# A change to a kernel

A Trainium2 kernel in raw Bass. Each change is traced through the code before it is run; then its result is given, and at the end why.

## The inputs

From the reference program:

~~~python
D_MODEL = 1024
BATCH = 1
SEQ = 256
DEPTH = 2
MEM_LEN = 256
CONV_CH = D_MODEL // 4
CONV_WIDTH = 31
CONV_PAD = (CONV_WIDTH - 1) // 2
DIFF_HEADS = 4
DIFF_W = D_MODEL // 2
DIFF_DV = DIFF_W // DIFF_HEADS
DIFF_DH = DIFF_DV // 2
DIFF_QK_W = DIFF_HEADS * 2 * DIFF_DH
MEM_HEADS = 4
MEM_W = D_MODEL // 4
MEM_DH = MEM_W // MEM_HEADS
MIX_W = CONV_CH + DIFF_W + MEM_W
IN_W = 2 * CONV_CH + 2 * DIFF_QK_W + DIFF_W + MEM_W
D_FF = 4 * D_MODEL
N_BUCKETS = 32
MAX_DISTANCE = 128
Q_BLOCK = 128
ALPHA = (2.0 * DEPTH) ** 0.25
BETA = (8.0 * DEPTH) ** -0.25
LN_EPS = 1e-5
DEPTH_2 = 1
CHUNK = 64
EPS = 1e-6
ATTN_HEADS = 16
HEAD_DIM = 64
Q_RANK = 256
KV_RANK = 128
IDX_HEADS = 16
IDX_DIM = 64
TOPK_MAX = 256
NUM_BUCKETS = 32
D_INNER = 2 * D_MODEL
SSD_HEADDIM = 64
SSD_HEADS = D_INNER // SSD_HEADDIM
SSD_GROUPS = 8
D_STATE = 128
CONV_W = 4
CONV_DIM = D_INNER + 2 * SSD_GROUPS * D_STATE
D_FF_2 = -(-8 * D_MODEL // (3 * 256)) * 256
IN_COLS = int(sum(IN_SIZES))
def setup_inputs(seed=0):
    out = dict(first_inputs(seed))
    for name, value in second_inputs(seed + 1).items():
        if name != "x":
            out[name + "_2"] = value
    return out
def setup_inputs(seed=0):
    import zlib
    import numpy as np
    out = dict(_drawn_inputs(seed))
    spreads = {}
    factors = {'conv_b': 7.12,
     'conv_ln_g': 8.0,
     'conv_ln_b': 8.0,
     'lambda_q1': 3.715,
     'lambda_k1': 3.048,
     'lambda_q2': 4.105,
     'lambda_k2': 4.213,
     'diff_norm_g': 8.0,
     'post_norm_mix_2': 3.797,
     'pre_norm_ffn_2': 2.833,
     'post_norm_ffn_2': 4.113,
     'q_norm_2': 5.859,
     'kv_norm_2': 8.0,
     'rel_bias_2': 4.253,
     'kidx_norm_2': 6.589,
     'conv_b_2': 8.0,
     'd_skip_2': 3.568,
     'ssd_norm_2': 4.002}
    for name, (base, spread) in spreads.items():
        noise = np.random.default_rng([zlib.crc32(name.encode()), seed]).standard_normal(out[name].shape)
        drawn = base * np.exp(spread * noise) if base else spread * noise
        out[name] = __import__('jax').numpy.asarray(drawn.astype(out[name].dtype))
    for name, factor in factors.items():
        out[name] = (out[name] * factor).astype(out[name].dtype)
    return out
~~~

## The kernel

This version passes the check below. Parts that the changes do not touch are left out, as marked.

~~~python
from contextlib import ExitStack
import numpy as np
import concourse.bass as bass
from concourse import mybir
ALU = mybir.AluOpType
ACT = mybir.ActivationFunctionType
F32 = mybir.dt.float32
I32 = mybir.dt.int32
X = mybir.AxisListType.X
P = 128
T = 256
TT = T // P
D = 1024
DC = D // P
DEPTH = 2
# ... lines 16 to 20 left out
LN_EPS = 1e-5
RMS_EPS = 1e-6
RING = 3
ACCS = 4
# ... lines 25 to 35 left out
LAYER_ROWS = {"b_in": (0, 18), "conv_b": (18, 2), "conv_ln_g": (20, 2), "conv_ln_b": (22, 2), "b_out": (24, 8),
              "ln1_g": (32, 8), "ln1_b": (40, 8), "ln2_g": (48, 8), "ln2_b": (56, 8), "diff_norm_g": (64, 1),
              "conv_w": (65, 62)}
SHARED_ROWS = {"emb_ln_g": (0, 8), "emb_ln_b": (8, 8), "ada_b_2": (16, 48), "pre_norm_mix_2": (64, 8),
# ... lines 40 to 54 left out
SSD_HEADS = 32
# ... lines 56 to 80 left out
    before = 16 * DEPTH * LAYER_UNITS // RING
    return before + 16 * sum(len(BLOCK_UNITS[m]) for m in range(n % RING, n + 1, RING))
class Steps:
# ... lines 84 to 89 left out
        self.before, self.layer, self.n = self.n, layer, self.n
# ... lines 91 to 93 left out
    def mark(self, ins):
        self.n += 1
        ins.then_inc(self.semaphore, 1)
    def sync(self, back=0):
        self.engine.wait_ge(self.semaphore, self.layer * self.per_layer + self.n - back)
    def link(self, ins):
        self.mark(ins)
        self.sync()
def build(nc, a, out, stop=None):
    with ExitStack() as ctx:
# ... lines 104 to 108 left out
        ident = sb("ident", [P, P])
        sumcol = sb("sumcol", [P, 1])
        ones = sb("ones", [P, 4, P])
        pcol = sb("pcol", [P, 5, P])
# ... lines 113 to 139 left out
        lo = sb("lo", [P, 1])
# ... lines 141 to 145 left out
        posk = sb("posk", [P, 64], I32)
        posq = hid[:, 30, :].bitcast(I32)
        post = sb("post", [P, TT], I32)
        posqf = sb("posqf", [P, T])
        thr = sb("thr", [P, 64])
        postf = sb("postf", [P, TT])
        adm = sb("adm", [P, TT, T])
        per_head = sb("per_head", [P, 3, SSD_HEADS])
        expa = sb("expa", [P, SSD_HEADS])
        dskip = sb("dskip", [P, 16])
# ... lines 156 to 188 left out
        silc = sb("silc", [P, 2, DC])
# ... lines 190 to 192 left out
        prow = small[:, 0:3, :].rearrange("p a (b c) -> p (a b) c", c=P)
# ... lines 194 to 198 left out
        bn = sb("bn", [P, TT, 2, 6])
        mv = sb("mv", [P, TT, 2])
        rs0 = sb("rs0", [P, TT])
        xtok = hid[:, 0:8, :].rearrange("p a b -> p (a b)").rearrange("p (t d) -> p t d", t=TT)
        mtok = hid[:, 8:16, :].rearrange("p a b -> p (a b)").rearrange("p (t d) -> p t d", t=TT)
# ... lines 204 to 209 left out
        consts_in, x_in, mem_in, small_in, bias_out, bias_in = map(sem, (
# ... lines 211 to 213 left out
        filled = sem("filled")
        drained = sem("drained")
        act_seq, dve_seq = sem("act_seq"), sem("dve_seq")
        silc_exp = sem("silc_exp")
        ada_summed, ada_full, ada_back = sem("ada_summed"), sem("ada_full"), sem("ada_back")
        xnorm, xnorm_exp = sem("xnorm"), sem("xnorm_exp")
        le_ready, zeroed = sem("le_ready"), sem("zeroed")
# ... lines 221 to 228 left out
        h_ready, xtok_ready = sem("h_ready"), sem("xtok_ready")
# ... lines 230 to 235 left out
        pos_in, consts2_in, adm_ready = sem("pos_in"), sem("consts2_in"), sem("adm_ready")
# ... lines 237 to 239 left out
        pre_used, silu_done = sem("pre_used"), sem("silu_done")
        dt_sum, dt_exp, dt_log, da_ready = map(sem, ("dt_sum", "dt_exp", "dt_log", "da_ready"))
        cb_full, cb_free, ab_full, d_ready, dexp_ready, m_ready = map(sem, (
            "cb_full", "cb_free", "ab_full", "d_ready", "dexp_ready", "m_ready"))
        gate_used, ys_ready, zy_ready, zsq_ready, gy_ready, mix2_ready = map(sem, (
            "gate_used", "ys_ready", "zy_ready", "zsq_ready", "gy_ready", "mix2_ready"))
        xres_ready, hf_ready, fin_ready, msq_ready = map(sem, ("xres_ready", "hf_ready", "fin_ready", "msq_ready"))
        units = layer_units()
# ... lines 248 to 266 stand in the diff
                    sp.wait_ge(used, l * LAYER_UNITS + n + 1)
                    whole = a[name].rearrange("k (l n) -> l k n", l=DEPTH) if name == "ada_w_2" else a[name]
                    src = whole[bass.ds(l, 1), k0 * P:(k0 + kn) * P, c0:c0 + cn]
                    sp.dma_start(ring[:, s, 0:kn, 0:cn], src.rearrange("o (k p) n -> p (o k) n", p=P))\
                        .then_inc(loaded[s], 16)
            for n, parts in enumerate(BLOCK_UNITS):
                s = n % RING
                sp.wait_ge(used, DEPTH * LAYER_UNITS + n + 1)
                flat = ring[:, s].rearrange("p k n -> p (k n)")
                for name, k0, kn, c0, cn, at_col in parts:
                    if name == "w_uv_2":
                        sp.dma_start(flat[:, 0:1024].rearrange("p (h d) -> p h d", d=64),
                                     a[name].rearrange("h c d -> c h d")).then_inc(loaded[s], 16)
                        continue
                    src = a[name][k0 * P:(k0 + kn) * P, c0:c0 + cn].rearrange("(k p) n -> p k n", p=P)
                    dst = ring[:, s, 0:kn, at_col:at_col + cn] if cn <= UCOLS else flat[:, 0:kn * cn].rearrange("p (k n) -> p k n", n=cn)
                    sp.dma_start(dst, src).then_inc(loaded[s], 16)
            for t in range(TT):
                sp.wait_ge(out_ready, 2 * t + 2)
                sp.dma_start(out[0, t * P:(t + 1) * P, :], otok[:, t, :]).then_inc(stored, 16)
            sp.wait_ge(stored, 16 * TT)
        @block.gpsimd
        def _(pool):
            for dst, name in ((tri, "k_tri"), (lo, "k_lo"), (diff, "k_diff"), (tab2, "rel_bias_2")):
                pool.dma_start(dst[:, :], a[name]).then_inc(consts2_in, 16)
            pool.dma_start(groups[:, :, :], a["k_groups"]).then_inc(consts2_in, 16)
            for i, name in enumerate(("dt_bias_2", "a_log_2", "d_skip_2")):
                pool.dma_start(per_head[:, i, :], a[name].rearrange("(o h) -> o h", o=1).broadcast_to([P, SSD_HEADS]))\
                    .then_inc(consts2_in, 16)
            positions = a["positions_2"]
            for g in range(4):
                pool.dma_start(posk[32 * g:32 * g + 32, :], positions[:, 64 * g:64 * g + 64].broadcast_to([32, 64])).then_inc(pos_in, 16)
# ... lines 299 to 305 stand in the diff
                for t in range(TT):
# ... lines 307 to 323 stand in the diff
            act.dma_start(prow[:, 3, :], a["conv_w_2"].rearrange("t (c p) -> (t c) p", p=P)).then_inc(small_in, 16)
            act.dma_start(prow[0:32, 4, :], a["conv_b_2"].rearrange("(c p) -> c p", p=P)).then_inc(small_in, 16)
            for j in range(2):
                act.dma_start(prow[32:33, 4, 64 * j:64 * j + 64], a["kidx_norm_2"].rearrange("(o d) -> o d", o=1))\
                    .then_inc(small_in, 16)
            steps = Steps(act, act_seq, ACT_STEPS)
            act.sem_inc(drained, ACCS)
            act.sem_inc(pt_ready, 1)
            act.sem_inc(o_drained, 1)
            bank = [0]
            def full():
                act.wait_ge(filled, steps.layer * LAYER_ACCS + bank[0] + 1)
# ... lines 336 to 360 stand in the diff
                    c = 2 * j + i
                    ins = act.activation(x[:, c, :], b[:, i, :], ACT.Identity, scale=pcol[:, 2, c:c + 1],
                                         bias=pcol[:, 2, 8 + c:9 + c])
                    ins.then_inc(drained if i else x_ready, 1)
            def exponentials(i):
                act.wait_ge(nm_ready, l * STEPS + i + 1)
                for j in range(2):
                    ins = act.activation(pr[:, i % 2, j, :], lg[:, i % 2, j, :], ACT.Exp, bias=nm[:, i % 2, j:j + 1],
                                         accum_out=zz[:, i % 2, j:j + 1])
                ins.then_inc(exp_done, 1)
            def weights_back(i, n):
                act.wait_ge(t_full, l * STEPS + i + 1)
                act.activation(pt[:, i % 2, 0:n, :], ptb[:, 0:n, :], ACT.Copy).then_inc(pt_ready, 1)
            def output_back(i):
# ... lines 375 to 377 left out
                if i < DIFF_STEPS:
                    ins = act.activation(dst, pvb[:, 0, :], ACT.Identity, bias=lcol[:, 2 + h:3 + h])
                else:
                    ins = act.activation(dst, pvb[:, 0, :], ACT.Copy)
# ... lines 382 to 394 left out
            def norm_out(g0, b0, count):
                for c in range(DC):
                    act.wait_ge(yn_ready, count + c // 2 + 1)
                    act.activation(x[:, c, :], y[:, c, :], ACT.Identity, scale=pc[:, g0 + c:g0 + c + 1],
                                   bias=pc[:, b0 + c:b0 + c + 1]).then_inc(x_ready, 1)
            def statistics(which):
                b = full()
                act.activation(st[:, :, :], b[:, :, :], ACT.Copy).then_inc(drained, 1)
                act.wait_ge(var_ready, 2 * l + which + 1)
                steps.link(act.activation(stw[:, 0, :], stw[:, 0, :], ACT.Ln, bias=LN_EPS))
                act.activation(stw[:, 1, :], stw[:, 0, :], ACT.Exp, scale=-0.5).then_inc(rstd_ready, 1)
# ... lines 406 to 408 left out
            with act.Fori(0, DEPTH) as l:
                steps.begin_layers(l)
                bank[0] = 0
                def full():
                    act.wait_ge(filled, l * LAYER_ACCS + HEAD_ACCS + bank[0] + 1)
                    bank[0] += 1
                    return acc[(bank[0] - 1) % ACCS]
# ... lines 416 to 420 left out
                ins.then_inc(drained, 1)
                b = full()
                act.activation(vm, b[:, :, :], ACT.Copy).then_inc(drained, 1)
# ... lines 424 to 427 left out
                ins.then_inc(drained, 1)
# ... lines 429 to 431 left out
                ins.then_inc(drained, 1)
                for j in range(2):
# ... lines 434 to 436 left out
                    ins.then_inc(drained, 1)
                for j in range(2):
# ... lines 439 to 443 left out
                    ins.then_inc(drained, 1)
                for k in range(STEPS + 2):
                    slot(k)
                    if k < 2:
                        b = full()
                        act.activation(v[:, 2 * k:2 * k + 2, :], b[:, :, :], ACT.Copy).then_inc(drained, 1)
                    elif k < 4:
                        b = full()
                        biased(qmT[:, k - 2, :], b[:, 0, :], 14 + k).then_inc(drained, 1)
                    elif k in (4, 6, 8, 10):
                        h = (k - 4) // 2
                        b = full()
                        act.activation(rst[:, h % 2, :], b[:, 0, :], ACT.Ln, bias=LN_EPS).then_inc(drained, 1)
                        act.wait_ge(drained, l * LAYER_ACCS + HEAD_ACCS + ACCS + bank[0])
                        act.activation(rst[:, h % 2, :], rst[:, h % 2, :], ACT.Exp, scale=-0.5).then_inc(rms_ready, 1)
                    if k == 5:
                        b = full()
                        act.activation(cst[:, 0, :], b[:, 0, :], ACT.Copy).then_inc(drained, 1)
# ... lines 462 to 464 left out
                    if k == 7:
                        b = full()
                        act.activation(cst[:, 1, :], b[:, 0, :], ACT.Ln, bias=LN_EPS).then_inc(drained, 1)
                        act.wait_ge(drained, l * LAYER_ACCS + HEAD_ACCS + ACCS + bank[0])
                        act.activation(cst[:, 1, :], cst[:, 1, :], ACT.Exp, scale=-0.5).then_inc(cstat, 1)
                    if k == 9:
                        act.wait_ge(cnorm, l + 1)
                        for i in range(2):
                            ins = act.activation(ca[:, i, :], cy[:, i, :], ACT.Identity, scale=pc[:, 20 + i:21 + i],
                                                 bias=pc[:, 22 + i:23 + i])
                            steps.mark(ins)
                        steps.sync()
                        act.activation(ce, ca, ACT.Exp, scale=-1.0).then_inc(cexp, 1)
                for j in range(4):
# ... lines 479 to 481 left out
                    ins.then_inc(drained, 1)
# ... lines 483 to 486 left out
                for j in range(FC // 2):
                    b = full()
                    act.activation(hid[:, 2 * j:2 * j + 2, :], b[:, :, :], ACT.Relu).then_inc(drained, 1)
                    act.wait_ge(drained, l * LAYER_ACCS + HEAD_ACCS + ACCS + bank[0])
                    act.activation(hid[:, 2 * j:2 * j + 2, :], hid[:, 2 * j:2 * j + 2, :], ACT.Square).then_inc(h_ready, 1)
                act.wait_ge(ada_full, l + 1)
                act.activation(mod[:, bass.ds(l, 1), :].rearrange("p o c -> p (o c)"),
                               ptb[:, 0, 0:24], ACT.Copy).then_inc(ada_back, 1)
                for j in range(4):
                    b = full()
                    act.activation(y[:, 2 * j:2 * j + 2, :], b[:, :, :], ACT.Copy).then_inc(drained, 1)
# ... lines 498 to 505 left out
            def copied(dst, src, func=ACT.Copy, **more):
                act.activation(dst, src, func, **more).then_inc(drained, 1)
            def own_drain():
                act.wait_ge(drained, DONE + bank[0])
            def inverse_rms(eps=RMS_EPS):
# ... lines 511 to 513 left out
                act.activation(stw[:, 1, :], stw[:, 0, :], ACT.Exp, scale=-0.5).then_inc(rstd_ready, 1)
            def modulated(first, gain, shift):
                for c in range(DC):
                    act.wait_ge(yn_ready, first + c // 2 + 1)
                    act.activation(y[:, c, :], y[:, c, :], ACT.Identity, scale=mcol[:, gain, c:c + 1],
                                   bias=mod2[:, shift + c:shift + c + 1]).then_inc(h2_ready, 1)
            act.wait_ge(x_ready, 4 + 16 * DEPTH)
            act.wait_ge(consts2_in, 16 * 8)
            act.activation(expa[:, :], per_head[:, 1, :], ACT.Exp).then_inc(dt_exp, 1)
# ... lines 523 to 538 left out
            for i in range(2):
# ... lines 540 to 543 left out
                act.activation(latr[i], latr[i], ACT.Exp, scale=-0.5).then_inc(lat_rstd, 1)
# ... lines 545 to 560 left out
            def output_back2(i):
                act.wait_ge(o_full, DEPTH * STEPS + i + 1)
                t, j = i // 8, i % 8
                act.activation(q2[:, 2 * j:2 * j + 2, t * P:(t + 1) * P], pvb[:, :, :], ACT.Copy).then_inc(o_drained, 1)
# ... lines 565 to 586 left out
            act.activation(dte[:, :, :], dte[:, :, :], ACT.Ln, bias=1.0).then_inc(dt_log, 1)
# ... lines 588 to 602 left out
            def decays(g):
                for u in range(2):
                    act.wait_ge(d_ready, 2 * g + u + 1)
                    act.activation(dec[:, 2 * u:2 * u + 2, :], dec[:, 2 * u:2 * u + 2, :], ACT.Exp).then_inc(dexp_ready, 1)
# ... lines 607 to 645 left out
            modulated(8 * DEPTH + 8, 1, 24)
# ... lines 647 to 657 left out
            for t in range(TT):
                for j in range(2):
                    b = full()
                    act.activation(otok[:, t, 512 * j:512 * j + 512], b[:, :, :].rearrange("p a b -> p (a b)"), ACT.Copy)\
                        .then_inc(out_ready, 1)
        @block.vector
        def _(dve):
            steps = Steps(dve, dve_seq, DVE_STEPS)
            tt, ts, stt = dve.tensor_tensor, dve.tensor_scalar, dve.scalar_tensor_tensor
            dve.sem_inc(s_free, 2)
            steps.mark(dve.memset(upad[:, :, :], 0.0))
# ... lines 669 to 689 stand in the diff
            for i in range(2):
                steps.mark(tt(lpr[:, i, :], lqk[:, 2 * i, :], lqk[:, 2 * i + 1, :], ALU.mult))
            steps.sync()
            dve.tensor_reduce(le[:, 0, :, :], lpr[:, :, :].rearrange("p i (l d) -> p i l d", l=DEPTH), X, ALU.add)\
               .then_inc(le_ready, 1)
            dve.wait_ge(lam_exp, 1)
            steps.link(tt(lam[:, :, 0], le[:, 1, 1, :], le[:, 1, 0, :], ALU.subtract))
            steps.link(tt(lam[:, :, 0], lam[:, :, 0], lam[:, :, 3], ALU.subtract))
            steps.link(ts(lam[:, :, 1], lam[:, :, 0], 1.0, None, ALU.add))
            dve.wait_ge(silc_exp, 1)
# ... lines 700 to 716 stand in the diff
                    bias = bias1[:, i:i + 1, :].broadcast_to([P, 2, T])
                    ins = stt(lg[:, i % 2, :, :], scr[i % 2][:, :, :], 64 ** -0.5, bias, ALU.mult, ALU.add)
                else:
                    ins = ts(lg[:, i % 2, :, :], scr[i % 2][:, :, :], 64 ** -0.5, None, ALU.mult)
                ins.then_inc(s_free, 1)
                dve.wait_ge(s_free, l * STEPS + i + 3)
                dve.tensor_reduce(nm[:, i % 2, :], lg[:, i % 2, :, :], X, ALU.max, negate=True).then_inc(nm_ready, 1)
            def attention(i, diff=False):
                dve.wait_ge(exp_done, l * STEPS + i + 1)
                s = i % 2
                steps.link(dve.reciprocal(rz[:, s, :], zz[:, s, :]))
                if diff:
                    steps.link(tt(rz[:, s, 1:2], rz[:, s, 1:2], lc[:, 0:1], ALU.mult))
                    steps.link(ts(at[:, s, 0, :], pr[:, s, 0, :], rz[:, s, 0:1], None, ALU.mult))
                    stt(at[:, s, 0, :], pr[:, s, 1, :], rz[:, s, 1:2], at[:, s, 0, :], ALU.mult, ALU.add)\
                        .then_inc(at_ready, 1)
                else:
                    for j in range(2):
                        ins = ts(at[:, s, j, :], pr[:, s, j, :], rz[:, s, j:j + 1], None, ALU.mult)
# ... lines 736 to 738 left out
            def residual(j, value, count):
                dve.wait_ge(drained, value)
                pair = slice(2 * j, 2 * j + 2)
                stt(y[:, pair, :], x[:, pair, :], ALPHA, y[:, pair, :], ALU.mult, ALU.add).then_inc(y_ready, 1)
            def normalise(which, drained_value):
                dve.wait_ge(drained, drained_value)
                steps.link(tt(stw[:, 0, :], st[:, 0, :], st[:, 0, :], ALU.mult))
                tt(stw[:, 0, :], st[:, 1, :], stw[:, 0, :], ALU.subtract).then_inc(var_ready, 1)
                for j in range(4):
                    pair = slice(2 * j, 2 * j + 2)
                    steps.mark(tt(y[:, pair, :], y[:, pair, :], over(st[:, 0, :], 2), ALU.subtract))
                dve.wait_ge(rstd_ready, 2 * l + which + 1)
                for j in range(4):
# ... lines 752 to 757 stand in the diff
                done = l * LAYER_ACCS + HEAD_ACCS + ACCS
                dve.wait_ge(x_ready, 16 * l + 4)
                dve.wait_ge(drained, done - 0)
                steps.mark(dve.tensor_copy(pc[:, 0:127], pcol[:, bass.ds(l, 1), 0:127].rearrange("p o c -> p (o c)")))
                steps.mark(dve.tensor_copy(lc[:, :], lam[:, bass.ds(l, 1), :].rearrange("p o c -> p (o c)")))
                steps.sync()
                steps.mark(ts(lcol[:, 0:2], pc[:, 2:4], -1.0, None, ALU.mult))
                steps.mark(ts(lcol[:, 2:6], pc[:, 12:16], lc[:, 1:2], None, ALU.mult))
                steps.sync()
                ts(lcol[:, 6:7], pc[:, 64:65], lc[:, 2:3], None, ALU.mult).then_inc(cur_ready, 1)
                dve.wait_ge(drained, done + 4)
                steps.link(ts(ce, ce, 1.0, None, ALU.add))
                steps.link(dve.reciprocal(ce, ce))
                steps.link(tt(upad[:, :, PAD:PAD + T], ca, ce, ALU.mult))
                for c in range(2):
                    steps.mark(ts(cy[:, c, :], upad[:, c, 0:T], pc[:, 65 + c:66 + c], pc[:, 18 + c:19 + c], ALU.mult, ALU.add))
                for tap in range(1, TAPS):
                    for c in range(2):
# ... lines 776 to 780 left out
                        else:
                            steps.mark(ins)
                for k in range(STEPS + 1):
# ... lines 784 to 792 left out
                    if k == 5:
                        dve.wait_ge(drained, done + 14)
                        tt(cy, cy, over(cst[:, 0, :], 2), ALU.subtract).then_inc(csub, 1)
# ... lines 796 to 822 left out
            def bank_out(n):
                dve.wait_ge(drained, DONE + n)
            def times_rstd(dst, src, count):
                dve.wait_ge(rstd_ready, 2 * DEPTH + count)
                for j in range(4):
                    pair = slice(2 * j, 2 * j + 2)
                    tt(dst[:, pair, :], src[:, pair, :], over(stw[:, 1, :], 2), ALU.mult).then_inc(yn_ready, 1)
            dve.wait_ge(ada_back, DEPTH)
# ... lines 831 to 837 left out
            def bias_steps(ci):
                if ci >= 2:
                    dve.wait_ge(filled, HEAD_ACCS + DEPTH * LAYER_ACCS + 7 + 2 * (ci - 1))
                tt(steps_of[ci % 2], over(posqf[:, :], 8), thr[:, 8 * ci:8 * ci + 8].unsqueeze(2).broadcast_to([P, 8, T]),
                   ALU.is_le).then_inc(step_ready, 1)
# ... lines 843 to 852 left out
            stt(kvn[:, :], kvki[:, 0, :], pcol[:, 2, 98:99], latr[0][:, 1, :], ALU.mult, ALU.mult).then_inc(lat_ready, 1)
            dve.wait_ge(lat_rstd, 2)
            for i in range(2):
                half = slice(64 * i, 64 * i + 64)
# ... lines 857 to 891 left out
            def select(t):
# ... lines 893 to 895 left out
                src = isc
                for r in range(TOPK // 8):
# ... lines 898 to 900 left out
                    src = iwork
                steps.link(tt(adm[:, t, :], isc[:, t, :], iwork[:, t, :], ALU.is_equal))
                steps.link(ts(adm[:, t, :], adm[:, t, :], OUT, None, ALU.mult))
            def logits2(i):
                t, j = i // 8, i % 8
                dve.wait_ge(s_full, DEPTH * STEPS + i + 1)
                stt(lg[:, i % 2, :, :], scr[i % 2][:, :, :], P ** -0.5, bias2[:, t, 2 * j:2 * j + 2, :], ALU.mult, ALU.add)\
                    .then_inc(s_free, 1)
                dve.wait_ge(s_free, DEPTH * STEPS + i + 3)
# ... lines 910 to 979 left out
            def gained(j):
                dve.wait_ge(zsq_ready, j + 1)
                for i in range(2):
                    c = 2 * j + i
                    ts(ys[:, c, :], ys[:, c, :], pcol[:, 2, 99 + c:100 + c], None, ALU.mult).then_inc(gy_ready, 1)
# ... lines 985 to 990 left out
            dve.wait_ge(rstd_ready, 2 * DEPTH + 2)
# ... lines 992 to 1001 left out
            def add_normalised(count, yn, gain, dst, done_sem):
                bank_out(count)
                times_rstd(y, y, yn)
                for c in range(DC):
                    dve.wait_ge(yn_ready, 8 * DEPTH + 4 * (yn - 2) + c // 2 + 1)
# ... lines 1007 to 1010 left out
            for j in range(FC2 // 2):
                bank_out(108 + 2 * j)
                pair = slice(2 * j, 2 * j + 2)
# ... lines 1014 to 1016 left out
        def _(pe):
# ... lines 1018 to 1020 left out
            def mm(dst, w, m, start, stop):
                ins = pe.matmul(dst, w, m, start=start, stop=stop, skip_group_check=True)
                if to_release[0] and not stop:
                    to_release[0] -= 1
                    ins.then_inc(used, 1)
                return ins
            def head_bank():
                b = acc[bank[0] % ACCS]
                pe.wait_ge(drained, bank[0] + 1)
# ... lines 1030 to 1044 stand in the diff
                for i in range(2):
                    for t in range(TT):
                        c = 2 * j + i
                        ins = pe.transpose(b[:, i, t * P:(t + 1) * P], mtok[:, t, c * P:(c + 1) * P], ident[:, :])
                ins.then_inc(filled, 1)
            for h in range(4):
# ... lines 1051 to 1056 stand in the diff
                for i in range(2):
                    for t in range(TT):
                        c = 2 * j + i
                        ins = pe.transpose(b[:, i, t * P:(t + 1) * P], xtok[:, t, c * P:(c + 1) * P], ident[:, :])
                ins.then_inc(filled, 1)
            def scores(i):
                pe.wait_ge(s_free, l * STEPS + i + 1)
                h, t = i // 2, i % 2
                q = qT[:, h] if i < DIFF_STEPS else qmT[:, h - 4]
# ... lines 1066 to 1068 left out
            def transposes(i, pairs):
                pe.wait_ge(at_ready, l * STEPS + i + 1)
                pe.wait_ge(pt_ready, l * STEPS + i + 1)
                for j in range(pairs):
                    for kt in range(TT):
                        ins = pe.transpose(ptb[:, 2 * j + kt, :], at[:, i % 2, j, kt * P:(kt + 1) * P], ident[:, :])
# ... lines 1075 to 1087 left out
                            head = 2 * (h - 4) + j
                            ins = pe.matmul(pvb[64 * j:64 * j + 64, 0, :], vm[:, kt, 64 * head:64 * head + 64],
                                            pt[:, i % 2, 2 * j + kt, :], start=kt == 0, stop=kt == TT - 1)
                ins.then_inc(o_full, 1)
            def slot(k):
                if k < STEPS:
                    scores(k)
                if 0 <= k - 1 < STEPS:
# ... lines 1096 to 1101 stand in the diff
                done = l * LAYER_ACCS + HEAD_ACCS
                def free_bank():
                    pe.wait_ge(drained, done + bank[0] + 1)
                    bank[0] += 1
                    return acc[(bank[0] - 1) % ACCS]
                def ready(n):
                    pe.wait_ge(drained, done + ACCS + n)
                def next_unit():
# ... lines 1110 to 1113 left out
                def features(w, tiles, moving):
                    for j in range(0, len(tiles), 2):
# ... lines 1116 to 1119 left out
                        ins.then_inc(filled, 1)
                if True:
# ... lines 1122 to 1127 left out
                    ins.then_inc(filled, 1)
# ... lines 1129 to 1134 left out
                for k in range(STEPS + 2):
# ... lines 1136 to 1142 left out
                    if k < 2:
# ... lines 1144 to 1148 left out
                        ins.then_inc(filled, 1)
# ... lines 1150 to 1157 left out
                    elif k in (4, 6, 8, 10):
# ... lines 1159 to 1161 left out
                        pe.matmul(b[:, 0, :], ones[:, 2, :], osq, start=True, stop=True).then_inc(filled, 1)
                    if k == 5:
# ... lines 1164 to 1167 left out
                        ins.then_inc(filled, 1)
                    if k == 7:
# ... lines 1170 to 1173 left out
                        ins.then_inc(filled, 1)
                    if k >= 11:
# ... lines 1176 to 1178 left out
                        for n, c in {11: ((1, 2), (2, 3)), 12: ((3, 4), (4, 0), (4, 1)), 13: ((5, 5), (5, 6), (5, 7))}[k]:
# ... lines 1180 to 1182 left out
                            for j in range(DC):
                                ins = mm(bs[j // 2][:, j % 2, :], ws[j // 4][:, c, j % 4 * P:(j % 4 + 1) * P],
                                         mixed[:, c, :], c == 2 and j % 2 == 0, c == 7)
                                if c == 7 and j % 2:
                                    ins.then_inc(filled, 1)
                        if k == 13:
                            to_release[0] += 2
                def statistics(which):
# ... lines 1191 to 1195 left out
                    ins.then_inc(filled, 1)
# ... lines 1197 to 1213 left out
                for half in range(2):
                    bs = [free_bank() for _ in range(2)]
                    for u in range(4):
                        w = next_unit()
                        for k in range(DC):
# ... lines 1219 to 1221 left out
                            for j in range(4):
                                ins = mm(bs[j // 2][:, j % 2, :], w[:, k, j * P:(j + 1) * P], hid[:, kk, :],
                                         kk == 0 and j % 2 == 0, kk == FC - 1)
                                if kk == FC - 1 and j % 2:
                                    ins.then_inc(filled, 1)
# ... lines 1227 to 1239 left out
            def mean_squares(semaphore, first, per, src, chunks, which=0, col=0, b=None, last=True):
# ... lines 1241 to 1246 left out
                if last:
                    ins.then_inc(filled, 1)
                return b
            pe.wait_ge(consts2_in, 16 * 8)
# ... lines 1251 to 1260 left out
            ins.then_inc(filled, 1)
# ... lines 1262 to 1265 left out
            ins.then_inc(filled, 1)
            to_release[0] += 1
            b = free_bank()
            pe.matmul(b[:, 0, 0:HEADS2], diff[:, :], tab2[:, :], start=True, stop=True).then_inc(filled, 1)
# ... lines 1270 to 1275 left out
            for ci in range(8):
                pe.wait_ge(step_ready, ci + 1)
                for t in range(TT):
# ... lines 1279 to 1283 left out
                    ins.then_inc(filled, 1)
# ... lines 1285 to 1288 left out
            ins.then_inc(filled, 1)
            for n in (16, 8):
                w = next_unit().rearrange("p k n -> p (k n)")
                for j in range(0, n, 2):
# ... lines 1293 to 1297 left out
                    ins.then_inc(filled, 1)
                to_release[0] += 1
            def index_scores(i):
                t, j = i // 8, i % 8
                if i == 0:
                    pe.wait_ge(s_free, DEPTH * STEPS + 2)
# ... lines 1304 to 1309 left out
            def scores2(i):
                t, j = i // 8, i % 8
                pe.wait_ge(s_free, DEPTH * STEPS + i + 1)
# ... lines 1313 to 1317 left out
            def values2(i):
                pe.wait_ge(pt_ready, DEPTH * STEPS + i + 2)
                pe.wait_ge(o_drained, DEPTH * STEPS + i + 1)
# ... lines 1321 to 1346 left out
            ins.then_inc(filled, 1)
            to_release[0] += 1
            w = next_unit().rearrange("p k n -> p (k n)")
            pe.wait_ge(o_drained, DEPTH * STEPS + STEPS2 + 1)
            for j in range(4):
                b = free_bank()
                for h in range(4 * j, 4 * j + 4):
                    half = 64 * (h % 2)
                    ins = mm(b[half:half + 64, h // 2 % 2, :], w[:, 64 * h:64 * h + 64], q2[:, h, :], True, True)
                ins.then_inc(filled, 1)
            to_release[0] += 1
            ready(57)
            for u in range(2):
# ... lines 1360 to 1363 left out
                if u == 0:
# ... lines 1365 to 1368 left out
                    mm(b[:, 1, 0:SSD_HEADS], tri[:, 0:P], da[:, 1, :], False, True).then_inc(filled, 1)
                else:
# ... lines 1371 to 1374 left out
                    ins.then_inc(filled, 1)
            pe.wait_ge(silu_done, 4)
            for t in range(TT):
                for j in range(4):
# ... lines 1379 to 1382 left out
                    ins.then_inc(filled, 1)
# ... lines 1384 to 1398 left out
            for g in range(SSD_GROUPS):
# ... lines 1400 to 1410 left out
                for q in range(4):
                    h = 4 * g + q
                    half = slice(64 * (q % 2), 64 * (q % 2) + 64)
                    mm(b[half, q // 2, :], xtok2[:, 0, 64 * h:64 * h + 64], mat[:, g % 2, q, 0:T], True, False)
                    ins = mm(b[half, q // 2, P:T], xtok2[:, 1, 64 * h:64 * h + 64], mat[:, g % 2, q, T:KEPT], False, True)
                ins.then_inc(filled, 1)
# ... lines 1417 to 1419 left out
            def long_product(src, chunks, per_unit, semaphore, per):
                bs = [free_bank() for _ in range(2)]
                for k0 in range(0, chunks, per_unit):
                    w = next_unit()
                    for k in range(min(per_unit, chunks - k0)):
                        kk = k0 + k
                        pe.wait_ge(semaphore, kk // per + 1)
                        for j in range(4):
                            ins = mm(bs[j // 2][:, j % 2, :], w[:, k, j * P:(j + 1) * P], src[:, kk, :],
                                     kk == 0 and j % 2 == 0, kk == chunks - 1)
                            if kk == chunks - 1 and j % 2:
                                ins.then_inc(filled, 1)
# ... lines 1432 to 1449 left out
            for t in range(TT):
                for j in range(2):
# ... lines 1452 to 1456 left out
                    ins.then_inc(filled, 1)
            assert to_release[0] == 0 and units_done[0] == len(BLOCK_UNITS), (to_release, units_done, bank)
def constants():
    rel = np.arange(-(T - 1), T + 1)
    half, exact = 16, 8
# ... lines 1462 to 1477 left out
    lo = np.full((32,), 1e9, np.float32)
    diff = np.zeros((32, 32), np.float32)
    lo[0], diff[b2[0], 0] = -1e9, 1
# ... lines 1481 to 1503 left out
~~~

## The check

Each version is built for the chip and then run in the instruction-level simulator with its race detector on. The run must end, and the outputs must be finite and agree with the reference within bounds. A version can fail by a data race, a semaphore race, a deadlock, NaN or inf, wrong values, a read of memory that it has not written, or a refusal by the build. The simulator fills memory that was never written with NaN and refuses most reads of bytes that still belong to an earlier tile.

## Change 1, to the kernel above

~~~diff
--- before.py
+++ after.py
@@ -248,19 +248,29 @@
         block = ctx.enter_context(nc.Block())
         def rows_of(name, dram):
             return dram.rearrange("(r p) -> r p", p=P)
+        SMALL_DMAS = 2 * len(LAYER_ROWS) + len(SHARED_ROWS) + 4
+        def layer_rows(queue, l):
+            for name, (r, n) in LAYER_ROWS.items():
+                src = a[name][l]
+                if name == "conv_w":
+                    src = src.rearrange("t (c p) -> (t c) p", p=P)
+                else:
+                    src = src.rearrange("(r p) -> r p", p=P)
+                queue.dma_start(prow[r:r + n, l, :], src).then_inc(small_in, 16)
         @block.sync
         def _(sp):
             sp.sem_inc(used, RING)
+            sp.dma_start(xtok, a["x"][0].rearrange("(t p) d -> p t d", p=P)).then_inc(x_in, 16)
+            sp.dma_start(mtok, a["mem"][0].rearrange("(t p) d -> p t d", p=P)).then_inc(mem_in, 16)
             sp.dma_start(ident[:, :], a["k_ident"]).then_inc(consts_in, 16)
             sp.dma_start(ones[:, :, :], a["k_ones"]).then_inc(consts_in, 16)
             sp.dma_start(oneh, a["k_onehot"]).then_inc(consts_in, 16)
             sp.dma_start(tab1[:, :], a["rel_bias"]).then_inc(consts_in, 16)
             sp.dma_start(lam[:, :, 2:4], a["k_lam"]).then_inc(lam_in, 16)
-            sp.dma_start(xtok, a["x"][0].rearrange("(t p) d -> p t d", p=P)).then_inc(x_in, 16)
-            sp.dma_start(mtok, a["mem"][0].rearrange("(t p) d -> p t d", p=P)).then_inc(mem_in, 16)
             for i, name in enumerate(("lambda_q1", "lambda_k1", "lambda_q2", "lambda_k2")):
                 sp.dma_start(lqk[:, i, :], a[name].rearrange("(o l) d -> o (l d)", o=1).broadcast_to([P, DEPTH * 64]))\
                     .then_inc(lam_in, 16)
+            layer_rows(sp, 1)
             with sp.Fori(0, DEPTH) as l:
                 for n, (name, k0, kn, c0, cn) in enumerate(units):
                     s = n % RING
@@ -299,7 +309,7 @@
             pool.dma_start(posq, positions.broadcast_to([P, T])).then_inc(pos_in, 16)
             for t in range(TT):
                 pool.dma_start(post[:, t:t + 1], positions[:, t * P:(t + 1) * P].rearrange("o p -> p o")).then_inc(pos_in, 16)
-            pool.wait_ge(drained, ACCS + 12)
+            pool.wait_ge(drained, ACCS + 8)
             pool.dma_start(strips[0:4 * P * 2 * T].rearrange("(h p j) -> p h j", p=P, h=4), offs).then_inc(bias_out, 16)
             pool.wait_ge(bias_out, 16)
             for h in range(4):
@@ -307,17 +317,9 @@
                     first = h * P * 2 * T + T - 1 - t * P
                     src = strips[first:first + P * (2 * T - 1)].rearrange("(p j) -> p j", p=P)[:, 0:T]
                     pool.dma_start(bias1[:, h * TT + t, :], src).then_inc(bias_in, 16)
-        SMALL_DMAS = 2 * len(LAYER_ROWS) + len(SHARED_ROWS) + 4
         @block.scalar
         def _(act):
-            for l in range(DEPTH):
-                for name, (r, n) in LAYER_ROWS.items():
-                    src = a[name][l]
-                    if name == "conv_w":
-                        src = src.rearrange("t (c p) -> (t c) p", p=P)
-                    else:
-                        src = src.rearrange("(r p) -> r p", p=P)
-                    act.dma_start(prow[r:r + n, l, :], src).then_inc(small_in, 16)
+            layer_rows(act, 0)
             for name, (r, n) in SHARED_ROWS.items():
                 src = a[name].rearrange("b (r p) -> (b r) p", p=P) if name == "c_2" else a[name].rearrange("(r p) -> r p", p=P)
                 act.dma_start(prow[r:r + n, 2, :], src).then_inc(small_in, 16)
@@ -336,25 +338,25 @@
                 bank[0] += 1
                 return acc[(bank[0] - 1) % ACCS]
             act.preload_act_table_set("natural_log_exp_and_others")
-            b = full()
-            act.activation(pcol[:, 0:2, 0:127], b[:, :, 0:127], ACT.Copy).then_inc(drained, 1)
-            for i, n in ((2, 123), (3, 128), (4, 33)):
-                b = full()
-                act.activation(pcol[:, i, 0:n], b[:, 0, 0:n], ACT.Copy).then_inc(drained, 1)
             for j in range(4):
                 b = full()
                 act.activation(memT[:, 2 * j:2 * j + 2, :], b[:, :, :], ACT.Copy).then_inc(drained, 1)
-            act.wait_ge(drained, ACCS + 2)
-            act.activation(silc[:, 0, :], pcol[:, 2, 115:123], ACT.Exp, scale=-1.0).then_inc(silc_exp, 1)
+            act.wait_ge(xnorm, 1)
+            steps.link(act.activation(rs0[:, :], mv[:, :, 1], ACT.Ln, bias=LN_EPS))
+            act.activation(rs0[:, :], rs0[:, :], ACT.Exp, scale=-0.5).then_inc(xnorm_exp, 1)
             for h in range(4):
                 b = full()
                 act.activation(offs[:, h, :], b[:, :, :], ACT.Copy).then_inc(drained, 1)
             act.wait_ge(lam_in, 16 * 5)
             act.wait_ge(le_ready, 1)
             act.activation(le[:, 1, :, :], le[:, 0, :, :], ACT.Exp).then_inc(lam_exp, 1)
-            act.wait_ge(xnorm, 1)
-            steps.link(act.activation(rs0[:, :], mv[:, :, 1], ACT.Ln, bias=LN_EPS))
-            act.activation(rs0[:, :], rs0[:, :], ACT.Exp, scale=-0.5).then_inc(xnorm_exp, 1)
+            b = full()
+            act.activation(pcol[:, 0:2, 0:127], b[:, :, 0:127], ACT.Copy).then_inc(drained, 1)
+            for i, n in ((2, 123), (3, 128), (4, 33)):
+                b = full()
+                act.activation(pcol[:, i, 0:n], b[:, 0, 0:n], ACT.Copy).then_inc(drained, 1)
+            act.wait_ge(drained, ACCS + 10)
+            act.activation(silc[:, 0, :], pcol[:, 2, 115:123], ACT.Exp, scale=-1.0).then_inc(silc_exp, 1)
             for j in range(4):
                 b = full()
                 for i in range(2):
@@ -669,21 +671,17 @@
             dve.memset(sumcol[:, :], 1.0)
             dve.memset(kiz[:, :, :], 0.0)
             dve.memset(pre[:, :, :, :], 0.0)
-            dve.wait_ge(pos_in, 16 * 7)
-            dve.wait_ge(consts2_in, 16 * 8)
-            steps.mark(dve.tensor_copy(posqf[:, :], posq))
-            steps.mark(dve.tensor_copy(thr[:, :], posk[:, :]))
+            dve.wait_ge(x_in, 16)
+            for t in range(TT):
+                for j in range(2):
+                    steps.mark(dve.bn_stats(bn[:, t, j, :], xtok[:, t, 512 * j:512 * j + 512]))
             steps.sync()
-            steps.mark(ts(thr[:, :], thr[:, :], lo[:, 0:1], None, ALU.subtract))
-            steps.mark(ts(posq, posq, 6, None, ALU.arith_shift_right))
-            steps.mark(ts(post[:, :], post[:, :], 6, None, ALU.arith_shift_right))
-            steps.sync()
-            steps.link(dve.tensor_copy(postf[:, :], post[:, :]))
             for t in range(TT):
-                steps.mark(ts(adm[:, t, :], posq, postf[:, t:t + 1], None, ALU.is_le))
-            for i in range(2):
-                half = slice(64 * i, 64 * i + 64)
-                steps.mark(dve.tensor_copy(dskip[half, :], per_head[half, 2, :].rearrange("p (c i) -> p c i", i=2)[:, :, i]))
+                ins = dve.bn_aggr(mv[:, t, :], bn[:, t, :, :].rearrange("p a b -> p (a b)"))
+            ins.then_inc(xnorm, 1)
+            dve.wait_ge(xnorm_exp, 1)
+            for t in range(TT):
+                ts(xtok[:, t, :], xtok[:, t, :], mv[:, t, 0:1], rs0[:, t:t + 1], ALU.subtract, ALU.mult).then_inc(xtok_ready, 1)
             dve.memset(kz[64:128, 0, :, :], 0.0).then_inc(zeroed, 1)
             dve.memset(kz[0:64, 1, :, :], 0.0).then_inc(zeroed, 1)
             dve.wait_ge(lam_in, 16 * 5)
@@ -700,17 +698,6 @@
             steps.link(ts(silc[:, 0, :], silc[:, 0, :], 1.0, None, ALU.add))
             steps.link(dve.reciprocal(silc[:, 0, :], silc[:, 0, :]))
             steps.link(tt(silc[:, 1, :], silc[:, 0, :], pcol[:, 2, 115:123], ALU.mult))
-            dve.wait_ge(x_in, 16)
-            for t in range(TT):
-                for j in range(2):
-                    steps.mark(dve.bn_stats(bn[:, t, j, :], xtok[:, t, 512 * j:512 * j + 512]))
-            steps.sync()
-            for t in range(TT):
-                ins = dve.bn_aggr(mv[:, t, :], bn[:, t, :, :].rearrange("p a b -> p (a b)"))
-            ins.then_inc(xnorm, 1)
-            dve.wait_ge(xnorm_exp, 1)
-            for t in range(TT):
-                ts(xtok[:, t, :], xtok[:, t, :], mv[:, t, 0:1], rs0[:, t:t + 1], ALU.subtract, ALU.mult).then_inc(xtok_ready, 1)
             def logits(i):
                 dve.wait_ge(s_full, l * STEPS + i + 1)
                 if i < DIFF_STEPS:
@@ -752,6 +739,21 @@
                     pair = slice(2 * j, 2 * j + 2)
                     steps.sync(3 - j)
                     tt(y[:, pair, :], y[:, pair, :], over(stw[:, 1, :], 2), ALU.mult).then_inc(yn_ready, 1)
+            dve.wait_ge(pos_in, 16 * 7)
+            dve.wait_ge(consts2_in, 16 * 8)
+            steps.mark(dve.tensor_copy(posqf[:, :], posq))
+            steps.mark(dve.tensor_copy(thr[:, :], posk[:, :]))
+            steps.sync()
+            steps.mark(ts(thr[:, :], thr[:, :], lo[:, 0:1], None, ALU.subtract))
+            steps.mark(ts(posq, posq, 6, None, ALU.arith_shift_right))
+            steps.mark(ts(post[:, :], post[:, :], 6, None, ALU.arith_shift_right))
+            steps.sync()
+            steps.link(dve.tensor_copy(postf[:, :], post[:, :]))
+            for t in range(TT):
+                steps.mark(ts(adm[:, t, :], posq, postf[:, t:t + 1], None, ALU.is_le))
+            for i in range(2):
+                half = slice(64 * i, 64 * i + 64)
+                steps.mark(dve.tensor_copy(dskip[half, :], per_head[half, 2, :].rearrange("p (c i) -> p c i", i=2)[:, :, i]))
             dve.wait_ge(bias_in, 16 * 8)
             with dve.Fori(0, DEPTH) as l:
                 steps.begin_layers(l)
@@ -1030,15 +1032,6 @@
                 bank[0] += 1
                 return b
             pe.wait_ge(consts_in, 16 * 4)
-            pe.wait_ge(zeroed, 2)
-            pe.wait_ge(small_in, 16 * SMALL_DMAS)
-            b = head_bank()
-            for i in range(2):
-                ins = pe.transpose(b[:, i, 0:127], prow[0:127, i, :], ident[0:127, 0:127])
-            ins.then_inc(filled, 1)
-            for i, n in ((2, 123), (3, 128), (4, 33)):
-                b = head_bank()
-                pe.transpose(b[:, 0, 0:n], prow[0:n, i, :], ident[0:n, 0:n]).then_inc(filled, 1)
             pe.wait_ge(mem_in, 16)
             for j in range(4):
                 b = head_bank()
@@ -1051,6 +1044,14 @@
                 b = head_bank()
                 pe.matmul(b[:, :, :], tab1[:, h:h + 1].broadcast_to([32, P]), oneh, start=True, stop=True)\
                   .then_inc(filled, 1)
+            pe.wait_ge(small_in, 16 * SMALL_DMAS)
+            b = head_bank()
+            for i in range(2):
+                ins = pe.transpose(b[:, i, 0:127], prow[0:127, i, :], ident[0:127, 0:127])
+            ins.then_inc(filled, 1)
+            for i, n in ((2, 123), (3, 128), (4, 33)):
+                b = head_bank()
+                pe.transpose(b[:, 0, 0:n], prow[0:n, i, :], ident[0:n, 0:n]).then_inc(filled, 1)
             pe.wait_ge(xtok_ready, TT)
             for j in range(4):
                 b = head_bank()
@@ -1096,6 +1097,7 @@
                     transposes(k - 1, 1 if k - 1 < DIFF_STEPS else 2)
                 if 0 <= k - 2 < STEPS:
                     values(k - 2)
+            pe.wait_ge(zeroed, 2)
             with pe.Fori(0, DEPTH) as l:
                 bank[0] = 0
                 units_done[0] = 0
~~~

### Trace

1. The hunks in order.
 - SP: the `xtok` and `mtok` loads move first. `layer_rows(sp, 1)` takes the layer 1 rows of `prow`, incrementing `small_in`.
 - Pool: the wait before reading `offs` goes from `ACCS + 12` to `ACCS + 8`.
 - ACT: `layer_rows(act, 0)` remains. The head order becomes memT, inverse deviation of x, offs, lambda Exp, four pcol banks, silc Exp (wait `ACCS + 10`), then x.
 - DVE: the x statistics move before the kz memsets. The position and `dskip` work moves to just before `bias_in`.
 - PE: the head order becomes mem transposes, table products, prow transposes, x transposes. `wait_ge(zeroed, 2)` moves to before the layer loop.

2. Do the split row DMAs still satisfy `SMALL_DMAS`? `LAYER_ROWS` has 11 names. SP issues 11 and ACT issues 11, then ACT issues the shared rows and 4 more: two `conv` loads and two copies of `kidx_norm_2`. The total is `2 * 11 + len(SHARED_ROWS) + 4`, which is the constant. The only printed wait asks for the full `16 * SMALL_DMAS`. The Trainium skill's page on DMA warns that partial counts on a shared semaphore prove nothing; a full total does. Destinations are `prow[r:r+n, 1]` and `prow[r:r+n, 0]`, disjoint. Rows 0 to 126 are filled, since 65 + 62 = 127, so the transpose of `prow[0:127, i, :]` reads only written rows. `layer_rows` stands in the scope of `build` before either block calls it, and plain copies are legal from SP.

3. Do PE and ACT pair the banks correctly? PE order: banks 1 to 4 mem, 5 to 8 offs, 9 to 12 prow, 13 to 16 x. ACT order: `memT` j = 0..3 takes fills 1 to 4, `offs` h = 0..3 takes 5 to 8, pcol 0:2 takes 9, pcol 2, 3 and 4 take 10, 11 and 12, and x takes 13 to 16. They match. For slot reuse, PE's fifth bank waits for `drained >= 5`, that is 4 initial plus the memT j = 0 drain. The ninth waits for 9, after the offs h = 0 drain. The sixteenth waits for 16, after fill 12 is drained. The head total stays 16, so layer offsets with `HEAD_ACCS` do not shift.

4. Are the absolute `drained` values right? Pool reads `offs` after `ACCS + 8` = 12, meaning eight drains, the last being offs h = 3. silc reads `pcol[:, 2, 115:123]`, drained tenth, and ACT waits for `ACCS + 10` = 14. x reads `pcol[:, 2, c]` for scale and bias after that same wait on the same queue. All increments of `drained` in the head are ACT's own, in its FIFO order, so neither wait can be met by another engine's increment.

5. Is there a cycle? DVE does its memsets, waits for `x_in`, and increments `xnorm`. ACT has by then needed only fills 1 to 4, which need `consts_in` and `mem_in`. ACT waits for `xnorm` and gives `xnorm_exp`; DVE normalises `xtok` and increments `xtok_ready` twice. DVE then waits for `lam_in`, gives `le_ready`, and waits for `lam_exp`. ACT reaches that after fills 5 to 8, which depend on its own memT drains. DVE waits for `silc_exp`, which ACT gives after fill 10; PE reaches that after `small_in`, a DMA total with no engine behind it. PE waits for `xtok_ready` 2, already given. DVE then does position work and waits for `bias_in`, which Pool can supply after 12 drains. Every wait points to earlier work; no cycle forms.

6. Does the statistics block keep its ordering? Four `bn_stats` are marked and `steps.sync()` precedes `bn_aggr`. `xnorm` is on the last `bn_aggr` and DVE engine order covers the first. ACT links the Ln before the in-place Exp. DVE waits for `xnorm_exp` before reading `mv` and `rs0`. The in-place write of `xtok` follows the reads by `bn_stats`, which were synced. PE waits for `TT` increments before transposing. All these waits moved with their block.

7. Does the moved position block lose its waits or upset step counts? It carries `pos_in` 112 and `consts2_in` 128, with the same two syncs and the link. Its marks stay outside the layer loop, so the cumulative count on entry to `begin_layers` is the same and the per-layer count is unchanged. The last marks, on `adm` and `dskip`, are covered by the first sync in layer 0. `posq` is `hid[:, 30, :]`: ACT's Relu reaches it at j = 15 in layer 0, behind `y`, `x` and attention work that DVE does only after this block and its sync. That closes the overwrite by the layer.

8. Does the late `zeroed` wait expose anything? The kz memsets are `[64:128, 0]` and `[0:64, 1]`. PE reads keys first in `scores` inside the loop, after the new wait. Formerly this wait also put every head fill, hence ACT's writes of memT, offs and pcol, behind the memsets and the position work. Now they can run together. Could `offs` share bytes with memset buffers? Their zeros have to last beyond the offs write in the working version, so sharing would already destroy them; the same holds for `adm`, `thr` and `posqf`, whose results must survive. `posq` is only temporary, so the argument does not cover it. `offs` holds 4 x 512 floats, eight `hid` slots if it is a view there; `xtok` takes 0:8 and `mtok` 8:16. Its defining line is left out, so overlap with slot 30 is neither shown nor excluded. This stays the residual risk.

9. Is the later `zeroed` increment safe for ACT in the layer? ACT's layer drains wait for fills that PE issues after `zeroed` 2, so the old memsets of `upad`, `kiz`, `pre` and kz precede them. DVE's own use of `upad` follows in its queue behind syncs. `sumcol` was also set before `zeroed`, and PE's loop comes after it.

10. Are lambda and silc values preserved? `le` is reduced after `lam_in` 80, its Exp waits for `le_ready`, and `lam` is linked as before. silc is read by DVE after `silc_exp`, which also implies pcol 2 has been written. Layer 0 copies pcol after waiting for `drained` with the full head count.

11. Weighing: bank pairing, counts, step totals and the wait graph all agree. The riskiest new access is ACT's `offs` write running beside DVE's late use of `posq` in `hid` slot 30; no printed line shows an overlap. For the other head accesses the bank order in step 3 and the waits at `ACCS + 8` and `ACCS + 10` close the danger. The forecast is that the version passes.

Verdict before the run: it passes the check (chance of passing: 87 in 100).

### Result

The version passed the check.

## Why change 1 passed

A near version deadlocked:

~~~text
DeadlockException: Deadlock detected!
simulate(): machine quiescent with 25 timeline(s) still parked — deadlock:
  core 0 I-1616: parked on SemWait { wait: SyncWait { sync_type: semaphore, id: 119, ant_name: Some("xnorm_exp"), wait_mode: sem_ge_imm, wait_value: Some(1), wait_reg: None }, receive_overhead_ns: 7 }
  core 0 I-3542: parked on SemWait { wait: SyncWait { sync_type: semaphore, id: 121, ant_name: Some("zeroed"), wait_mode: sem_ge_imm, wait_value: Some(2), wait_reg: None }, receive_overhead_ns: 12 }
[cut]
~~~

From that version to this one:

~~~diff
--- before.py
+++ after.py
@@ -1033,5 +1033,4 @@
                 return b
             pe.wait_ge(consts_in, 16 * 4)
-            pe.wait_ge(zeroed, 2)
             pe.wait_ge(mem_in, 16)
             for j in range(4):
@@ -1099,4 +1098,5 @@
                 if 0 <= k - 2 < STEPS:
                     values(k - 2)
+            pe.wait_ge(zeroed, 2)
             with pe.Fori(0, DEPTH) as l:
                 bank[0] = 0
~~~

The edit puts a new dependency ahead of the `kz` memsets. DVE now runs `dve.wait_ge(xnorm_exp, 1)` before the two memsets that increment `zeroed`. ACT increments `xnorm_exp` only after four `memT` copies. Each of those starts with `full()`, so PE must first issue the four `mtok` fills.

In this version PE needs only `consts_in`, `mem_in` and free banks for those fills. `pe.wait_ge(zeroed, 2)` stands just before `with pe.Fori(0, DEPTH) as l:`, so the path from the fills through ACT to DVE's memsets stays open. The wait still comes before `scores`, the first step in which the layer loop uses the keys.

The near version keeps that wait before `pe.wait_ge(mem_in, 16)`. Its message shows one instruction parked on `xnorm_exp` at 1 and another on `zeroed` at 2, which by the code are DVE and PE. The message is cut; the third party is likely ACT, waiting on `filled` at 1. PE needs DVE's memsets, DVE needs ACT's Exp, and ACT needs PE's first fill.

The deciding rule comes from the code and is confirmed by the message: a wait may not precede, on its queue, the work that its own increment depends on.

The trace in hindsight. The forecast was right. Step 5 decided it by stating that fills 1 to 4 "need `consts_in` and `mem_in`". It did not say that this holds only because the `zeroed` wait moved. Step 8 looked at that move for overlapping memory, not for a cycle, so the central risk was closed only implicitly.

Two numbers in step 5 are false. It says that Pool can supply `bias_in` "after 12 drains". The wait is `ACCS + 8` = 12 in value, of which 4 come from `act.sem_inc(drained, ACCS)`, so 8 drains suffice, as step 4 says. Step 5 also says that ACT gives `silc_exp` "after fill 10". The Exp stands after all four pcol banks on ACT's queue, so it needs fills 11 and 12 too. PE issues those after `small_in` and ACT's `offs` drains, which need from DVE only `xnorm`, given before DVE waits for `silc_exp`, so no cycle follows.

Steps 8 and 11 are also wrong that ACT's `offs` write can run beside DVE's position work. DVE reaches that work only after `silc_exp`, and ACT waits for `drained` at `ACCS + 10` before that Exp, so the `offs` writes are finished by then. If the two shared bytes, `offs` would overwrite the loaded `posq` before DVE reads it, or race with Pool's load of it. Step 8 rests on the left-out definition of `offs`. The pass settles that doubt for the simulator only; a chip was not run.

To carry over. When a head sequence is reordered so that an engine waits for another before it increments a semaphore, trace each early wait on that semaphore back through all the engines. Check that the waiting engine does not still owe the first fill on that path.
